# A change to a kernel

A Trainium2 kernel in raw Bass. Each change is traced through the code before it is run; then its result is given, and at the end why.

## The inputs

From the reference program:

~~~python
D_MODEL = 1024
BATCH = 1
SEQ = 256
DEPTH = 2
RMS_EPS = 1e-6
ROPE_THETA = 500000.0
Q_BLOCK = 128
A_HEADS = 8
A_KV_HEADS = 2
A_HEAD_DIM = 64
A_ROT = A_HEAD_DIM // 4
IDX_HEADS = 8
IDX_DIM = 32
IDX_ROT = IDX_DIM // 4
IDX_TOPK_MAX = 256
SC_W = 512
SC_KERNEL = 3
GM_W = 512
GM_GROUPS = 4
GM_GROUP_W = GM_W // GM_GROUPS
GM_CHUNK = 128
M_DINNER = 512
M_HEAD_DIM = 64
M_HEADS = M_DINNER // M_HEAD_DIM
M_GROUPS = 2
M_STATE = 64
M_CONV = 4
M_CHUNK = 128
M_BC = M_GROUPS * M_STATE
M_XBC = M_DINNER + 2 * M_BC
N_BRANCH = 4
BRANCH_W = 512
N_EXPERTS = 16
N_EXPERT_GROUPS = 4
EXPERTS_PER_GROUP = N_EXPERTS // N_EXPERT_GROUPS
TOP_K = 2
D_FF_EXPERT = 512
A_Q = A_HEADS * A_HEAD_DIM
A_KV = A_KV_HEADS * A_HEAD_DIM
IDX_Q = IDX_HEADS * IDX_DIM
IN_SPLITS = (A_Q, A_KV, A_KV, IDX_Q, IDX_DIM, IDX_HEADS,
             SC_W, SC_W, SC_W,
             2 * GM_W,
             M_DINNER, M_XBC, M_HEADS,
             N_BRANCH * D_MODEL)
IN_COLS = sum(IN_SPLITS)
~~~

The reference program's inputs, by name, type and shape:

~~~text
x: float32 [1, 256, 1024]
c: float32 [1, 1024]
positions: int32 [1, 256]
ada_w: float32 [2, 1024, 6144]
ada_b: float32 [2, 6144]
norm1_g: float32 [2, 1024]
w_in: float32 [2, 1024, 9008]
q_norm_g: float32 [2, 64]
k_norm_g: float32 [2, 64]
sc_conv_w: float32 [2, 3, 512]
g_v_norm_g: float32 [2, 512]
g_spatial_w: float32 [2, 4, 128, 128]
g_spatial_b: float32 [2, 4, 128]
m_conv_w: float32 [2, 4, 768]
m_conv_b: float32 [2, 768]
m_dt_bias: float32 [2, 8]
m_a_log: float32 [2, 8]
m_d: float32 [2, 8]
m_norm_g: float32 [2, 512]
w_branch: float32 [2, 4, 512, 1024]
w_out: float32 [2, 1024, 1024]
norm2_g: float32 [2, 1024]
router_w: float32 [1024, 16]
router_bias: float32 [16]
exp_w_gate: float32 [2, 16, 1024, 512]
exp_w_up: float32 [2, 16, 1024, 512]
exp_w_down: float32 [2, 16, 512, 1024]
~~~

## The kernel

This version passes the check below. Parts that the changes do not touch are left out, as marked.

~~~python
import math
from contextlib import ExitStack
import numpy as np
import concourse.bass as bass
from concourse import mybir
F32 = mybir.dt.float32
F32R = mybir.dt.float32r
I32 = mybir.dt.int32
ALU = mybir.AluOpType
ACT = mybir.ActivationFunctionType
AX_X = mybir.AxisListType.X
P = 128
D_MODEL, SEQ, DEPTH = 1024, 256, 2
TT = SEQ // P
KD = D_MODEL // P
W = 512
HK = KD // 2
# ... lines 18 to 33 left out
for _name, _n in (("norm1", KD), ("norm2", KD), ("adab", 6 * KD), ("scw", SC_K * CT), ("gvg", CT),
# ... lines 35 to 72 left out
PARTS = [3 if n == "B" else 2 if n == "C" or n[:2] == "b0" else 1 for n, _ in UNITS]
# ... lines 74 to 76 left out
PROJ_JOBS = ["C", "B", "A", "xbc", "gv", "z", "gu", "scc", "scx", "scb"]
PROJ_JOBS += [f"g{i}{j}" for i in BRANCH_ORDER for j in range(2)]
S_JOBS = ["h1_0", "h1_1", "qiT", "kiT"]
# ... lines 80 to 83 left out
S_JOBS += [f"rows{k}" for k in range(0, KD, 2)]
V_JOBS = ["h1_2", "h1_3", "wsT"]
# ... lines 86 to 95 left out
V_JOBS += ["h2_2", "h2_3", "router", "count", "place"] + [f"rows{k}" for k in range(1, KD, 2)] + ["back12", "back3", "pad"]
# ... lines 97 to 104 left out
NPJ, NSJ, NVJ = len(PROJ_JOBS), len(S_JOBS), len(V_JOBS)
# ... lines 106 to 112 left out
def hybrid_trunk(nc, x, c, positions, ada_w, ada_b, norm1_g, w_in, q_norm_g, k_norm_g, sc_conv_w,
# ... lines 114 to 117 left out
    with ctx:
        place = {}
        def sb(name, shape, dt=F32):
            place[name] = (nc.sbuf_base + 31) // 32 * 32
            return ctx.enter_context(nc.sbuf_tensor(name, [P] + shape, dt))
        def part_of(whole, name, word, shape, dt=F32R):
            return nc.alloc_sbuf_tensor_at(name, [P] + shape, dt, offset=place[whole] + 4 * word)
        def sem(name):
            return ctx.enter_context(nc.semaphore(name))
        bank = ctx.enter_context(nc.psum_tensor("bank", [P, 8, W], F32))
# ... lines 128 to 130 left out
        hT = sb("hT", [KD, SEQ])
# ... lines 132 to 135 left out
        ident = sb("ident", [P])
        tri = sb("tri", [P])
        late = sb("late", [P])
        future = sb("future", [SEQ])
# ... lines 140 to 142 left out
        c_raw = sb("c_raw", [KD])
        mod_sum = sb("mod_sum", [2, 2 * KD])
        pcol = sb("pcol", [P])
        cact = sb("cact", [KD])
# ... lines 147 to 149 left out
        rw = sb("rw", [KD, NE])
# ... lines 151 to 156 left out
        modc = sb("modc", [2, 2, KD])
# ... lines 158 to 225 left out
        h_low = part_of("hT", "h_low", 0, [KD, SEQ])
        h_high = part_of("ada_buf", "h_high", 0, [KD, SEQ])
        h1_high = [part_of("P_sb", "h1_high0", 0, [HK, SEQ]), part_of("P_sb", "h1_high1", 2048, [HK, SEQ])]
        h2_high = part_of("oT_gv", "h2_high", 0, [KD, SEQ])
        rw_parts = sb("rw_parts", [KD, 2 * NE], F32R)
# ... lines 231 to 237 left out
        words = iter((1024, 1024 + KD * ROWS, 1024 + 2 * KD * ROWS, 1024 + (2 * KD + TT) * ROWS))
        at = next(words)
        rowsT = part_of("bd_qt", "rowsT", at, [KD, ROWS], F32)
        rows_low = part_of("bd_qt", "rows_low", at, [KD, ROWS])
        rows_high = part_of("bd_qt", "rows_high", next(words), [KD, ROWS])
        pick = part_of("bd_qt", "pick", next(words), [TT, ROWS])
        back = part_of("bd_qt", "back", next(words), [3, SEQ], F32)
        assert place["bd_qt"] + 4 * (1024 + (2 * KD + TT) * ROWS + 3 * SEQ) <= mixer_end
# ... lines 246 to 256 left out
        first_loaded, first_used = [sem(f"first_loaded{k}") for k in range(KD)], sem("first_used")
        c_in = sem("c_in")
        acc_ready, acc_used = sem("acc_ready"), sem("acc_used")
        proj_evac = sem("proj_evac")
# ... lines 261 to 264 left out
        dve_step, CTd_ready = sem("dve_step"), sem("CTd_ready")
# ... lines 266 to 292 left out
        columns_in = sem("columns_in")
# ... lines 294 to 314 left out
        def ps(name):
            if name in S_JOBS:
                return bank[:, 6 + S_JOBS.index(name) % 2, :]
            return bank[:, 4 + V_JOBS.index(name) % 2, :]
        def pj(name):
            b = 2 * (PROJ_JOBS.index(name) % 2)
            return bank[:, b:b + 2, :]
        block = ctx.enter_context(nc.Block())
        @block.sync
        def _(sp):
# ... lines 325 to 342 left out
            for k in range(3, KD):
                load_first(k)
            load_rows(sp, 0)
            for l in range(DEPTH):
# ... lines 347 to 350 left out
                for n, (name, h) in enumerate(UNITS):
# ... lines 352 to 354 left out
                    if l == 0 and n < RING:
                        sp.wait_ge(first_used, n + 1)
# ... lines 357 to 405 left out
        def _(pool):
# ... lines 407 to 413 left out
            for tile, val in ((ident, 0.0), (tri, 1.0), (late, 0.0), (future, 0.0), (ones, 1.0)):
# ... lines 415 to 420 left out
            pool.affine_select(out=ident[:, :], in_=ident[:, :], compare_op=ALU.not_equal, fill=1.0,
# ... lines 422 to 426 left out
            pool.affine_select(out=future[:, :], in_=future[:, :], compare_op=ALU.is_ge, fill=-BIG,
# ... lines 428 to 468 left out
        def _(pe):
            mm, tr = nc.tensor.matmul, nc.tensor.transpose
            pe.sem_inc(proj_evac, 2)
# ... lines 472 to 475 left out
            def chunk_columns(b, c0, acc):
                for q in range(4):
                    last = mm(b[:, c0 + q:c0 + q + 1], acc[:, q * P:q * P + P], ones[:, 0:1], start=True, stop=True)
                return last
            for l in range(DEPTH):
                done = {"proj": 0, "s": 0, "v": 0, "unit": 0}
                NJ = {"proj": NPJ, "s": NSJ, "v": NVJ}
                JOBS = {"proj": PROJ_JOBS, "s": S_JOBS, "v": V_JOBS}
                EVAC = {"proj": proj_evac, "s": s_evac, "v": v_evac}
                def begin(kind, name):
                    assert JOBS[kind][done[kind]] == name, (name, JOBS[kind][done[kind]])
                    pe.wait_ge(EVAC[kind], l * NJ[kind] + done[kind] + 1)
                    done[kind] += 1
                    return pj(name) if kind == "proj" else ps(name)
                def parts(n, slot):
                    if isinstance(n, int) and HIGHS <= n < GATE0:
                        pe.wait_ge(w_split_pool, l * N_POOL + n - HIGHS + 1)
                    elif isinstance(n, int) and n < HIGHS:
                        pe.wait_ge(w_split, l * N_DVE + n + 1)
                    else:
                        pe.wait_ge(w_split, l * N_DVE + n - N_POOL + 1)
                    high = mixer_high[n] if isinstance(n, int) and n < MOE0 else w_high[slot % HIGHS]
                    return high[:, :, :], w_low[:, slot, :, :]
                def split_unit():
                    n = done["unit"]
                    done["unit"] += 1
                    return parts(n, n % RING)
                def exact_mm(out_, lhs, rhs, start, stop):
                    (lh, ll), (rh, rl) = lhs, rhs
                    mm(out_, lh, rh, start=start, stop=False, skip_group_check=True)
                    mm(out_, lh, rl, start=False, stop=False, skip_group_check=True)
                    return mm(out_, ll, rh, start=False, stop=stop, skip_group_check=True)
                def h_early(kk):
                    return h_high[:, kk, :], h_low[:, kk, :]
                def h_late(kk):
                    return h1_high[kk // HK][:, kk % HK, :], h_low[:, kk, :]
                def tok_project(out2, w, h, c0, n, hs, shared=False, first=None, tiles=range(TT)):
                    for t in tiles:
                        for k in range(HK):
                            last = exact_mm(out2[t], [part[:, t * P:t * P + P] for part in hs(HK * h + k)],
                                            [part[:, k, c0:c0 + n] for part in w],
                                            h == 0 and k == 0 and not (shared and t), h == 1 and k == HK - 1)
                        if first is not None and t == 0:
                            last.then_inc(first, 1)
                    return last
                def chan_project(b, w, h, c0, tiles, hs):
                    for m in tiles:
                        for k in range(HK):
                            last = exact_mm(b[:, m // 2, (m % 2) * SEQ:(m % 2) * SEQ + SEQ],
                                            [part[:, k, c0 + m * P:c0 + m * P + P] for part in w], hs(HK * h + k),
                                            h == 0 and k == 0 and m % 2 == 0, h == 1 and k == HK - 1)
                    return last
                def tok_job(name, n=W, hs=h_early):
                    b = begin("proj", name)
                    for h in range(2):
                        tok_project([b[:, t, 0:n] for t in range(TT)], split_unit(), h, 0, n, hs).then_inc(units_read, 1)
                def chan_job(name):
                    b = begin("proj", name)
                    for h in range(2):
                        chan_project(b, split_unit(), h, 0, range(CT), h_early).then_inc(units_read, 1)
                def modulate_transposes(norm):
                    for q in range(4):
                        b = begin("s" if q < 2 else "v", f"h{norm}_{q}")
                        for k in range(2):
                            for t in range(TT):
                                last = tr(b[:, (k * TT + t) * P:(k * TT + t + 1) * P],
                                          merged[:, t, (2 * q + k) * P:(2 * q + k + 1) * P], ident[:, :])
                        last.then_inc(s_ready if q < 2 else v_ready, 1)
                def mod_columns(name, n):
                    b = begin("v", name)
                    for i in range(2):
                        pe.wait_ge(acc_ready, l * GATE_CHUNKS + n + i + 2)
                        chunk_columns(b, 4 * i, ada_acc[:, (n + i) % 2, :]).then_inc(acc_used, 1)
                def mod_row(name, n):
                    b = begin("v", name)
                    pe.wait_ge(acc_ready, l * GATE_CHUNKS + n + 2)
                    mm(b[:, :], ones[:, :], ada_acc[:, n % 2, :], start=True, stop=True).then_inc(acc_used, 1)
                def layer_columns(layer):
                    pe.wait_ge(prow_in, (layer + 1) * (8 * 16))
                    tr(bank[:, 3, 0:PROWS], prow[0:PROWS, :], ident[0:PROWS, 0:PROWS])
                    pe.wait_ge(sums_ready, layer + 1)
                    for n in range(ADA_0):
# ... lines 558 to 569 stand in the diff
                    pe.wait_ge(h_split, l * 2 + h + 1)
                    w = split_unit()
                    tok_project([b[:, 0, t * 256:t * 256 + 256] for t in range(TT)], w, h, 0, 256, h_early, True)
                    chan_project(b[:, 1:2, :], w, h, 256, range(2), h_early).then_inc(units_read, 1)
                tok_job("B", SMALL)
                tok_job("A")
                b_xbc = begin("proj", "xbc")
                chan_project(b_xbc, split_unit(), 0, 0, range(CT), h_early).then_inc(units_read, 1)
                pe.wait_ge(idx_rope, l + 1)
                b = begin("s", "qiT")
                for g in range(2):
                    for t in range(TT):
                        last = tr(b[:, (g * TT + t) * P:(g * TT + t + 1) * P],
                                  qik[:, t, 4 * g:4 * g + 4, :].rearrange("p h d -> p (h d)"), ident[:, :])
                last.then_inc(s_ready, 1)
                b = begin("s", "kiT")
                for t in range(TT):
                    last = tr(b[:, t * P:t * P + P], kirep[:, t, :, :].rearrange("p r d -> p (r d)"), ident[:, :])
                last.then_inc(s_ready, 1)
                chan_project(b_xbc, split_unit(), 1, 0, range(CT), h_early).then_inc(units_read, 1)
                tok_job("gv")
                def dots(t, g):
                    ns = (t + 1) * P
                    for u in range(2):
                        b = begin("s", f"dot{t}{g}{u}")
                        mm(b[:, 0:2 * ns].rearrange("p (h s) -> p h s", h=2), qiT[:, g, t * P:t * P + P],
                           kiTd[:, 2 * u:2 * u + 2, 0:ns], start=True, stop=True).then_inc(s_ready, 1)
                pe.wait_ge(s_evac, l * NSJ + S_JOBS.index("kiT") + 1 + 2)
                dots(0, 0)
                b_z = begin("proj", "z")
                z_out = [b_z[:, t, :] for t in range(TT)]
                tok_project(z_out, split_unit(), 0, 0, W, h_early).then_inc(units_read, 1)
                dots(0, 1)
                w = split_unit()
                tok_project(z_out, w, 1, 0, W, h_early, tiles=(0,))
                dots(1, 0)
                tok_project(z_out, w, 1, 0, W, h_early, tiles=(1,)).then_inc(units_read, 1)
                dots(1, 1)
                pe.wait_ge(wsraw_in, (l + 1) * 16)
                b = begin("v", "wsT")
                for g in range(GG):
                    last = tr(b[:, g * P:g * P + P], wsraw[:, g, :], ident[:, :])
                last.then_inc(v_ready, 1)
                b_gu = begin("proj", "gu")
                chan_project(b_gu, split_unit(), 0, 0, range(CT), h_early).then_inc(units_read, 1)
                pe.wait_ge(qk_roped, l + 1)
                for half in range(2):
                    b = begin("s", f"qT{half}")
                    for i in range(2):
                        for t in range(TT):
                            o = (2 * half + i) * 2
                            last = tr(b[:, (i * TT + t) * P:(i * TT + t + 1) * P],
                                      qk[:, t, o:o + 2, :].rearrange("p h d -> p (h d)"), ident[:, :])
                    last.then_inc(s_ready, 1)
                b = begin("s", "kT")
                for t in range(TT):
                    last = tr(b[:, t * P:t * P + P], qk[:, t, AH:AH + 2, :].rearrange("p h d -> p (h d)"),
                              ident[:, :])
                last.then_inc(s_ready, 1)
                chan_project(b_gu, split_unit(), 1, 0, range(CT), h_early).then_inc(units_read, 1)
                def logits(t, pair):
                    ns = (t + 1) * P
                    for i in (2 * pair, 2 * pair + 1):
                        b = begin("v", f"lg{t}{i}")
                        mm(b[:, 0:2 * ns].rearrange("p (h s) -> p h s", h=2), qT[:, i, t * P:t * P + P],
                           kTd[:, :, 0:ns], start=True, stop=True).then_inc(v_ready, 1)
                pe.wait_ge(s_evac, l * NSJ + S_JOBS.index("kT") + 1 + 2)
                logits(0, 0)
                b_scc = begin("proj", "scc")
                chan_project(b_scc, split_unit(), 0, 0, range(CT), h_early).then_inc(units_read, 1)
                logits(0, 1)
                w = split_unit()
                chan_project(b_scc, w, 1, 0, range(0, 2), h_early)
                logits(1, 0)
                chan_project(b_scc, w, 1, 0, range(2, CT), h_early).then_inc(units_read, 1)
                logits(1, 1)
                b_scx = begin("proj", "scx")
                chan_project(b_scx, split_unit(), 0, 0, range(CT), h_early).then_inc(units_read, 1)
                pe.wait_ge(silu_ready, l + 1)
                for t in range(TT):
                    b = begin("s", f"xs{t}")
                    for m in range(CT):
                        last = tr(b[:, m * P:m * P + P], xbcT[:, m, t * P:t * P + P], ident[:, :])
                    last.then_inc(s_ready, 1)
                b = begin("s", "Bt")
                tr(b[:, 0:P], xbcT[:, 4, 0:P], ident[:, :]).then_inc(s_ready, 1)
# ... lines 656 to 658 left out
                mm(b[:, 0:16], tri[:, :], da, start=True, stop=True)
                mm(b[:, 16:32], ones[:, :], da, start=True, stop=True).then_inc(v_ready, 1)
                chan_project(b_scx, split_unit(), 1, 0, range(CT), h_early).then_inc(units_read, 1)
                pe.wait_ge(p_ready, l + 1)
                for i in range(4):
                    for u in range(2):
                        hd = i + 4 * u
                        b = begin("s", f"PT{i}{'ab'[u]}")
                        tr(b[:, 0:P], P_sb[:, hd, 0:P], ident[:, :])
                        tr(b[:, P:2 * P], P_sb[:, hd, P:2 * P], ident[:, :])
                        tr(b[:, 2 * P:3 * P], P_sb[:, hd, 2 * P:3 * P], ident[:, :]).then_inc(s_ready, 1)
# ... lines 670 to 672 left out
                    last = chan_project(b_scb, w, 0, 0, (i,), h_early)
                    if i == CT - 1:
                        last.then_inc(units_read, 1)
                    b = begin("s", f"PV{i}")
                    pe.wait_ge(s_evac, l * NSJ + S_JOBS.index(f"PT{i}b") + 1 + 2)
                    for u in range(2):
                        pt = PT[:, (i + 4 * u) * 3 * P:(i + 4 * u + 1) * 3 * P]
                        mm(b[:, u * SEQ:u * SEQ + SEQ], v_sb[:, 0, :], pt[:, 0:SEQ], start=(u == 0), stop=False,
                           skip_group_check=True)
                        last = mm(b[:, u * SEQ + P:u * SEQ + SEQ], v_sb[:, 1, :], pt[:, SEQ:3 * P], start=False,
                                  stop=True, skip_group_check=True)
                    last.then_inc(s_ready, 1)
                def cumulative(ch):
                    pe.wait_ge(R_ready, l * 2 + ch + 1)
                    for hh in range(2):
                        b = begin("v", f"ab{ch}{hh}")
                        mm(b[:, :], ones[:, :], scratch[:, ch * 1024 + hh * W:ch * 1024 + hh * W + W],
                           start=True, stop=True).then_inc(v_ready, 1)
                def chunk_output(ch):
                    b = begin("v", f"y{ch}")
                    pe.wait_ge(M_ready, l * 2 + ch + 1)
                    for hd in range(MH):
                        last = mm(b[:, hd * MP:hd * MP + MP], M_sb[:, hd, :], xdt[:, ch, hd * MP:hd * MP + MP],
                                  start=True, stop=True)
                    last.then_inc(v_ready, 1)
                cumulative(0)
                b = begin("s", "scT")
                pe.wait_ge(CTd_ready, l + 1)
                for c2 in range(TT):
                    last = mm(b[:, c2 * 256:c2 * 256 + 256].rearrange("p (g s) -> p g s", g=2),
                              xbcT[:, 4, c2 * P:c2 * P + P], CTd[:, :, c2 * P:c2 * P + P], start=True, stop=True)
                last.then_inc(s_ready, 1)
                chan_project(b_scb, split_unit(), 1, 0, range(CT), h_early).then_inc(units_read, 1)
                chunk_output(0)
                b = begin("s", "states")
                pe.wait_ge(ssd_in, l + 1)
                mm(b[:, :], Btok[:, :], xdtd[:, :], start=True, stop=True).then_inc(s_ready, 1)
                cumulative(1)
                b_g = begin("proj", "g10")
                g_out = [b_g[:, t, :] for t in range(TT)]
                tok_project(g_out, split_unit(), 0, 0, W, h_early).then_inc(units_read, 1)
                b = begin("v", "yoff")
                pe.wait_ge(s_evac, l * NSJ + S_JOBS.index("states") + 1 + 2)
                mm(b[:, :], xbcT[:, 5, P:2 * P], prevd[:, :], start=True, stop=True).then_inc(v_ready, 1)
                chunk_output(1)
                w = split_unit()
                tok_project(g_out, w, 1, 0, W, h_early, tiles=(0,))
                pe.wait_ge(gv_ready, l + 1)
                for q in range(2):
                    b = begin("v", f"mix{q}")
                    for g in range(2):
                        for ch in range(TT):
                            last = mm(b[:, (g * TT + ch) * P:(g * TT + ch + 1) * P],
                                      gv[:, ch, (2 * q + g) * P:(2 * q + g + 1) * P], wsT[:, 2 * q + g, :],
                                      start=True, stop=True)
                    last.then_inc(v_ready, 1)
                tok_project(g_out, w, 1, 0, W, h_early, tiles=(1,)).then_inc(units_read, 1)
                for n, (i, j) in enumerate(GATE_STEPS):
                    if i == 3 and j == 0:
                        pe.wait_ge(od_ready, l + 1)
                        for q in range(2):
                            b = begin("s", f"odT{q}")
                            for m in range(2):
                                for t in range(TT):
                                    last = tr(b[:, (m * TT + t) * P:(m * TT + t + 1) * P],
                                              y_sb[:, t, (2 * q + m) * P:(2 * q + m + 1) * P], ident[:, :])
                            last.then_inc(s_ready, 1)
                    if n == 1:
                        pe.wait_ge(h_moved, l + 1)
                    if n > 0:
                        tok_job(f"g{i}{j}", hs=h_late)
                    w = split_unit()
                    pe.wait_ge(o_split, l * NB + n // 2 + 1)
                    for t in range(TT):
                        b = begin("v", f"b{i}{j}{t}")
                        for k in range(CT):
                            ts = slice(t * P, t * P + P)
                            last = exact_mm(b[:, :], (o_high[:, k, ts], o_low[:, i, k, ts]),
                                            [part[:, k, :] for part in w], k == 0, k == CT - 1)
                        last.then_inc(units_read if t else v_ready, 1)
# ... lines 753 to 774 stand in the diff
                pe.wait_ge(rw_split, 2)
                for k in range(KD):
                    if k % HK == 0:
                        pe.wait_ge(h2_split, l * 2 + k // HK + 1)
                    mm(b[0:2 * NE, 0:SEQ], rw_parts[:, k, :], h2_high[:, k, :], start=k == 0, stop=False,
                       skip_group_check=True)
# ... lines 781 to 792 stand in the diff
                mm(b[:, 0:EG], ones[:, :], g1, start=False, stop=True, skip_group_check=True).then_inc(v_ready, 1)
                b = begin("v", "place")
# ... lines 795 to 800 stand in the diff
                    b = begin("sv"[k % 2], f"rows{k}")
                    for n, (part, t) in enumerate(((xn_high, 0), (xn_high, 1), (xn_low, 0), (xn_low, 1))):
                        last = mm(b[:, 0:ROWS], part[:, t, k * P:k * P + P], pick[:, t, :], start=n == 0, stop=n == 3,
                                  skip_group_check=True)
                    last.then_inc(v_ready if k % 2 else s_ready, 1)
                def backs():
                    b = begin("v", "back12")
                    for r in (1, 2):
                        for t in range(TT):
                            last = tr(b[0:CAPS[r], (r - 1) * SEQ + t * P:(r - 1) * SEQ + t * P + P],
                                      pick[:, t, ROW_AT[r]:ROW_AT[r] + CAPS[r]].bitcast(F32), ident[:, :])
                    last.then_inc(v_ready, 1)
                    b = begin("v", "back3")
                    for t in range(TT):
                        tr(b[0:CAPS[3], t * P:t * P + P], pick[:, t, ROW_AT[3]:ROW_AT[3] + CAPS[3]].bitcast(F32), ident[:, :])
                    pe.wait_ge(comb_ready, l + 1)
                    for r in (1, 2, 3):
                        c0 = SEQ + EPG * (r - 1)
                        for t in range(TT):
                            last = mm(b[0:CAPS[r], c0:c0 + EPG], pick[:, t, ROW_AT[r]:ROW_AT[r] + CAPS[r]].bitcast(F32),
                                      rk[:, 96 + EPG * t:96 + EPG * t + EPG], start=t == 0, stop=t == TT - 1,
                                      skip_group_check=True)
                    last.then_inc(v_ready, 1)
                    if "pad" in V_JOBS:
                        begin("v", "pad")
                def dense_project(b0, n):
                    for h in range(2):
                        w = parts(MOE0 + n + h, (n + h) % RING)
                        chan_project(bank[:, b0:b0 + 2, :], w, h, 0, range(CT), h_moe).then_inc(units_read, 1)
                def dense_down(e):
                    pe.wait_ge(hid_ready, l * NE + e + 1)
                    pe.wait_ge(dense_used, l * DENSE + e + 1)
                    for j in range(2):
                        n = down_unit(e) + j
                        w = parts(MOE0 + n, n % RING)
                        for t in range(TT):
                            for k in range(CT):
                                last = exact_mm(bank[:, 4 + 2 * t + j, :],
                                                [part[:, k, t * P:t * P + P] for part in (hid_high, hid_low)],
                                                [part[:, k, :] for part in w], k == 0, k == CT - 1)
                        last.then_inc(units_read, 1)
                def rows_half(b, n, h, r):
                    w = parts(MOE0 + n + h, (n + h) % RING)
                    rs = slice(ROW_AT[r], ROW_AT[r] + CAPS[r])
                    for k in range(HK):
                        kk = HK * h + k
                        last = exact_mm(bank[0:CAPS[r], b, :], (rows_high[:, kk, rs], rows_low[:, kk, rs]),
                                        [part[:, k, :] for part in w], kk == 0, kk == KD - 1)
                    last.then_inc(units_read, 1)
                def turn_hidden(e):
                    n = CAPS[e // EPG]
                    pe.wait_ge(hid_made, l * NE + e + 2)
                    for m in range(CT):
                        last = tr(bank[:, 1, m * P:m * P + n], hid_rows[0:n, m * P:m * P + P], ident[0:n, 0:n])
                    last.then_inc(hidT_in, 1)
                def rows_down(e):
                    r = e // EPG
                    n = CAPS[r]
                    pe.wait_ge(hid_ready, l * NE + e + 1)
                    if e % EPG == 0:
                        pe.wait_ge(dense_used, l * DENSE + DENSE + 1)
                        if r > 1:
                            pe.wait_ge(sum_ready, l * 4 + r - 1)
                    for j in range(2):
                        u = down_unit(e) + j
                        w = parts(MOE0 + u, u % RING)
                        for k in range(CT):
                            last = exact_mm(bank[0:n, 4 + j, :], (hidT_high[:, k, 0:n], hidT_low[:, k, 0:n]),
                                            [part[:, k, :] for part in w], e % EPG == 0 and k == 0,
                                            e % EPG == EPG - 1 and k == CT - 1)
                        last.then_inc(units_read, 1)
                def send_back(r, t, j, b):
                    n = CAPS[r]
# ... lines 874 to 879 stand in the diff
                        pe.wait_ge(silu_done, l * NE + e)
                    if r == 0:
                        dense_project(0, gate_unit(e))
                        if e == 0:
                            backs()
                        pe.wait_ge(hid_made, l * NE + e + 1)
                        dense_project(2, up_unit(e))
                    else:
                        if e == DENSE:
                            pe.wait_ge(rows_ready, l + 1)
                        rows_half(0, gate_unit(e), 0, r)
                        if e > DENSE:
                            turn_hidden(e - 1)
                        rows_half(0, gate_unit(e), 1, r)
                        pe.wait_ge(hid_made, l * NE + e + 1)
                        for h in range(2):
                            rows_half(2, up_unit(e), h, r)
                    if e == DENSE + 2:
                        pe.wait_ge(sums_ready, l + 2)
                        pe.wait_ge(dense_used, l * DENSE + DENSE + 1)
                        for j in range(2):
                            last = mm(bank[:, 6 + j, :], ones[:, :], ada_sums[:, j * W:j * W + W], start=True, stop=True)
                        last.then_inc(gate2_ready, 1)
                    if e == DENSE + 4 and l < DEPTH - 1:
                        layer_columns(l + 1)
                    if r > 1 and e % EPG in (1, 2):
                        gone, t = r - 1, e % EPG - 1
                        pe.wait_ge(sum_ready, l * 4 + gone)
                        pe.wait_ge(gate2_used, l + 1)
                        if gone + t > 1:
                            pe.wait_ge(back_used, l * 4 + 2 * (gone - 1) + t)
                        for j in range(2):
                            send_back(gone, t, j, 6 + j)
                    if e == 1:
                        pe.wait_ge(s_evac, (l + 1) * NSJ + 2)
                        pe.wait_ge(v_evac, (l + 1) * NVJ + 2)
                    if e > 0:
                        (dense_down if e <= DENSE else rows_down)(e - 1)
                turn_hidden(NE - 1)
                rows_down(NE - 1)
                pe.wait_ge(back_used, l * 4 + 4)
                for j in range(2):
                    pe.wait_ge(sum_ready, l * 4 + 3 + j)
                    for t in range(TT):
                        send_back(3, t, j, 6 + t if j == 0 else t)
        @block.scalar
        def _(act):
            A = nc.scalar.activation
            act.wait_ge(c_in, 16)
            A(cact[:, :], c_raw[:, :], ACT.Silu).then_inc(cact_ready, 1)
            act.wait_ge(angles_ready, 1)
            A(rope[:, :, :, :], ang[:, :, :, :], ACT.Sin).then_inc(rope_ready, 1)
            act.wait_ge(x_in, 16)
            for l in range(DEPTH):
                seen = {"s": 0, "proj": 0}
                def round_expert_unit(n):
                    act.wait_ge(slot_loaded[n % RING],
                                l * (16 * SLOT_L[n % RING]) + 16 * (SLOT_MIX[n % RING] + n // RING + 1))
                    act.wait_ge(units_read, l * UNITS_L + MOE0 + (n - HIGHS + 1 if n >= HIGHS else 0) + RING)
                    A(w_high[n % HIGHS][:, :, :], ring[:, n % RING, :, :], ACT.Copy).then_inc(w_rounded, 1)
                def round_mixer(n, layer=l):
                    cols = columns_of(n)
                    act.wait_ge(slot_loaded[n % RING], layer * (16 * SLOT_L[n % RING]) + 16 * LANDED[n])
                    if LAST_IN[n] is not None:
                        act.wait_ge(units_read, layer * UNITS_L + LAST_IN[n] + 1 + RING)
                    A(mixer_high[n][:, :, cols], ring[:, n % RING, :, cols], ACT.Copy).then_inc(w_rounded, 1)
                def round_after(name):
                    round_mixer(ROUND_AFTER[name])
                def round_branch(i):
                    A(o_high[:, :, :], oT[:, i, :, :], ACT.Copy).then_inc(o_rounded, 1)
                def job(kind, name):
                    if name in ROUND_BEFORE:
                        round_mixer(ROUND_BEFORE[name])
                    jobs = S_JOBS if kind == "s" else PROJ_JOBS
                    assert jobs[seen[kind]] == name, (name, jobs[seen[kind]])
                    seen[kind] += 1
                    if kind == "s":
                        act.wait_ge(s_ready, l * NSJ + seen[kind])
                    else:
                        act.wait_ge(units_read, l * UNITS_L + UNITS.index((name, 1)) + 1 + RING)
# ... lines 960 to 990 left out
                def modulate(norm):
                    act.wait_ge(modc_ready, l * 2 + norm)
                    for q in range(2):
                        b = job("s", f"h{norm}_{q}")
# ... lines 995 to 1013 left out
                copy(xbc[:, 4:6, M_K - 1:], b[:, 1, :].rearrange("p (m s) -> p m s", m=2)).then_inc(proj_evac, 1)
# ... lines 1015 to 1020 left out
                copy(qk[:, :, AH:AH + 2, :], b[:, :, 0:AG * AD].rearrange("p t (g d) -> p t g d", g=AG)
                     ).then_inc(proj_evac, 1)
# ... lines 1023 to 1027 left out
                last.then_inc(proj_evac, 1)
# ... lines 1029 to 1043 left out
                copy(xbc[:, 0:4, M_K - 1:], b[:, :, :].rearrange("p b (m s) -> p (b m) s", m=2)
                     ).then_inc(proj_evac, 1)
                round_after("xbc")
                b = job("proj", "gv")
                A(gv, b[:, :, :], ACT.Gelu).then_inc(proj_evac, 1)
# ... lines 1049 to 1061 left out
                act.wait_ge(proj_evac, l * NPJ + PROJ_JOBS.index("gv") + 1 + 2)
# ... lines 1063 to 1067 left out
                A(z_sb, b[:, :, :], ACT.Silu).then_inc(proj_evac, 1)
# ... lines 1069 to 1083 left out
                A(uT[:, :, :], b[:, :, :].rearrange("p b (m s) -> p (b m) s", m=2), ACT.Gelu).then_inc(proj_evac, 1)
# ... lines 1085 to 1132 left out
                copy(scb, b[:, :, :].rearrange("p b (m s) -> p (b m) s", m=2)).then_inc(proj_evac, 1)
# ... lines 1134 to 1150 left out
                for n, (i, j) in enumerate(GATE_STEPS):
# ... lines 1152 to 1168 left out
                    A(gsig[j], b[:, :, :], ACT.Sigmoid).then_inc(proj_evac, 1)
# ... lines 1170 to 1192 left out
                for k in range(0, KD, 2):
# ... lines 1194 to 1196 left out
                def silu_gate(e):
                    act.wait_ge(units_read, l * UNITS_L + MOE0 + gate_unit(e) + 2 + RING)
                    act.wait_ge(hid_made, l * NE + e + 1)
                    if e < DENSE:
                        A(sg.rearrange("p (b m) s -> p b (m s)", b=2), bank[:, 0:2, :], ACT.Silu).then_inc(silu_done, 1)
                    else:
                        n = CAPS[e // EPG]
                        A(sg_rows[0:n, :], bank[0:n, 0, :], ACT.Silu).then_inc(silu_done, 1)
                def round_hidden(e):
# ... lines 1206 to 1208 left out
                    else:
                        n = CAPS[e // EPG]
                        act.wait_ge(hidT_in, l * (NE - DENSE) + e - DENSE + 1)
                        A(hidT_high[:, :, 0:n], bank[:, 1, :].rearrange("p (m s) -> p m s", m=CT)[:, :, 0:n], ACT.Copy
# ... lines 1213 to 1216 left out
                act.wait_ge(v_evac, l * NVJ + V_JOBS.index(f"rows{KD - 1}") + 1 + 2)
# ... lines 1218 to 1235 left out
        def _(dve):
# ... lines 1237 to 1264 left out
            def weigh_first(k):
                acc = ada_sums[:, (MOE_CHUNKS - ADA_0) * W:]
                dve.wait_ge(first_loaded[k], 16)
                if k == 0:
                    dve.wait_ge(cact_ready, 1)
                    V.tensor_scalar(acc, first_w[0], cact[:, 0:1], None, ALU.mult).then_inc(first_used, 1)
                else:
                    dve.wait_ge(first_used, k)
                    V.scalar_tensor_tensor(out=acc, in0=first_w[k], scalar=cact[:, k:k + 1], in1=acc,
                                           op0=ALU.mult, op1=ALU.add).then_inc(first_used, 1)
# ... lines 1275 to 1304 left out
            for k in range(KD - 3):
# ... lines 1306 to 1310 left out
            for l in range(DEPTH):
# ... lines 1312 to 1345 left out
                def mod_cols(norm, layer):
                    a0 = (0 if norm == 1 else 3) * KD
                    step(V.tensor_tensor(modc[:, norm - 1, 1, :], mod_sum[:, norm - 1, 0:KD], col("adab", a0, KD),
                                         ALU.add))
                    step(V.tensor_tensor(modc[:, norm - 1, 0, :], mod_sum[:, norm - 1, KD:], col("adab", a0 + KD, KD),
                                         ALU.add))
                    settle()
                    V.scalar_tensor_tensor(out=modc[:, norm - 1, 0, :], in0=modc[:, norm - 1, 0, :], scalar=1.0,
                                           in1=col(f"norm{norm}", 0, KD), op0=ALU.add, op1=ALU.mult
                                           ).then_inc(modc_ready, 1)
                    dve.wait_ge(modc_ready, layer * 2 + norm)
                def modulate(norm):
                    for q in range(2, 4):
                        b = job(f"h{norm}_{q}")
# ... lines 1360 to 1365 left out
                def take_columns(layer):
                    dve.wait_ge(columns_in, layer + 1)
                    step(V.tensor_copy(mod_sum[:, 0, :], bank[:, 3, PROWS:PROWS + 2 * KD]))
                    V.tensor_copy(pcol[:, 0:PROWS], bank[:, 3, 0:PROWS]).then_inc(pcol_ready, 1)
# ... lines 1370 to 1372 left out
                if l == 0:
                    mean(1, 0)
                    weigh_first(KD - 3)
                    weigh_first(KD - 2)
# ... lines 1377 to 1379 left out
                if l == 0:
                    weigh_first(KD - 1)
                    dve.wait_ge(first_used, KD)
# ... lines 1383 to 1409 left out
                dve.wait_ge(proj_evac, l * NPJ + 2 + 2)
# ... lines 1411 to 1421 left out
                dve.wait_ge(proj_evac, l * NPJ + 3 + 2)
# ... lines 1423 to 1442 left out
                causal = [future[:, P:2 * P], future[:, :]]
# ... lines 1444 to 1524 left out
                dve.wait_ge(proj_evac, l * NPJ + PROJ_JOBS.index("xbc") + 1 + 2)
# ... lines 1526 to 1572 left out
                V.tensor_tensor(cx[:, :, 2:], cx[:, :, 2:], scc, ALU.mult).then_inc(proj_evac, 2)
                dve.wait_ge(proj_evac, l * NPJ + PROJ_JOBS.index("scx") + 1 + 2)
# ... lines 1575 to 1635 left out
                dve.wait_ge(proj_evac, l * NPJ + PROJ_JOBS.index("scb") + 1 + 2)
# ... lines 1637 to 1649 left out
                dve.wait_ge(proj_evac, l * NPJ + PROJ_JOBS.index("gu") + 1 + 2)
# ... lines 1651 to 1659 left out
                dve.wait_ge(proj_evac, l * NPJ + PROJ_JOBS.index("z") + 1 + 2)
# ... lines 1661 to 1676 left out
                if l == 0:
                    V.tensor_tensor(fold[:, :], ident[:, 0:NE], ident[:, NE:2 * NE], ALU.add).then_inc(rw_split, 1)
# ... lines 1679 to 1681 left out
                def take_sums(name):
# ... lines 1683 to 1689 left out
                    else:
                        part = {"mod67": 0, "mod89": 1}[name]
                        V.tensor_copy(mod_sum[:, 1, part * KD:part * KD + KD], b[:, 0:KD]).then_inc(v_evac, 1)
                for n, (i, j) in enumerate(GATE_STEPS):
# ... lines 1694 to 1696 left out
                    dve.wait_ge(proj_evac, l * NPJ + PROJ_JOBS.index(f"g{i}{j}") + 1 + 2)
# ... lines 1698 to 1757 left out
                def hidden(e):
                    dve.wait_ge(silu_done, l * NE + e + 1)
                    dve.wait_ge(units_read, l * UNITS_L + MOE0 + up_unit(e) + 2 + RING)
                    if e < DENSE:
                        V.tensor_tensor(hid.rearrange("p (b m) s -> p b (m s)", b=2),
                                        sg.rearrange("p (b m) s -> p b (m s)", b=2), bank[:, 2:4, :], ALU.mult
                                        ).then_inc(hid_made, 1)
                    else:
                        r, n = e // EPG, CAPS[e // EPG]
                        V.scalar_tensor_tensor(out=hid_rows[0:n, :], in0=sg_rows[0:n, :],
                                               scalar=slot_w[0:n, r - 1, e % EPG:e % EPG + 1], in1=bank[0:n, 2, :],
                                               op0=ALU.mult, op1=ALU.mult).then_inc(hid_made, 1)
                def split_hidden(e):
# ... lines 1771 to 1773 left out
                    else:
                        n = CAPS[e // EPG]
                        V.tensor_tensor(hidT_low[:, :, 0:n], bank[:, 1, :].rearrange("p (m s) -> p m s", m=CT)[:, :, 0:n],
                                        hidT_high[:, :, 0:n], ALU.subtract).then_inc(hid_ready, 1)
                def add_dense(e):
                    dve.wait_ge(units_read, l * UNITS_L + MOE0 + down_unit(e) + 2 + RING)
                    for t in range(TT):
                        o = merged[:, t, :].rearrange("p (b n) -> p b n", b=2)
                        of = bank[:, 4 + 2 * t:6 + 2 * t, :]
# ... lines 1783 to 1789 left out
                def gate_sum(r, c0, c1):
                    n = CAPS[r]
                    V.tensor_tensor(group_sum[0:n, c0:c1], bank[0:n, 4:6, :].rearrange("p b n -> p (b n)")[:, c0:c1],
                                    gate_bc[0:n, 1, c0:c1], ALU.mult).then_inc(sum_ready, 1)
                def add_back(r, t):
                    dve.wait_ge(back_in, l * 12 + 4 * (r - 1) + 2 * t + 2)
                    V.tensor_tensor(x_sb[:, t, :], x_sb[:, t, :], bank[:, 6:8, :].rearrange("p b n -> p (b n)"),
# ... lines 1797 to 1884 left out
                for k in range(1, KD, 2):
# ... lines 1886 to 1936 left out
                for e in range(1, NE):
# ... lines 1938 to 1973 left out
                    if e == DENSE + 2:
                        dve.wait_ge(gate2_ready, l + 1)
                        V.tensor_tensor(gate_bc[:, 1, :], gate_bc[:, 1, :],
                                        bank[:, 6:8, :].rearrange("p b n -> p (b n)"), ALU.add).then_inc(gate2_used, 1)
# ... lines 1978 to 1987 left out
                for j in range(2):
                    half = slice(j * W, j * W + W)
                    for t in range(TT):
                        dve.wait_ge(back_in, l * 12 + 8 + 2 * j + t + 1)
                        V.tensor_tensor(x_sb[:, t, half], x_sb[:, t, half], bank[:, 6 + t if j == 0 else t, :], ALU.add
# ... lines 1993 to 2018 left out
~~~

## The check

Each version is built for the chip and then run in the instruction-level simulator with its race detector on. The run must end, and the outputs must be finite and agree with the reference within bounds. A version can fail by a data race, a semaphore race, a deadlock, NaN or inf, wrong values, a read of memory that it has not written, or a refusal by the build. The simulator fills memory that was never written with NaN and refuses most reads of bytes that still belong to an earlier tile. The race detector takes semaphore waits and drains, with what follows from them, as order. Queue order serves between TensorE's matmuls and transposes, except in the row-tile case below; on another engine it does not order a compute instruction's write after an earlier compute instruction's read, whatever the distance. It also counts as data races, when nothing orders them, two engines on one PSUM bank and 32-partition quadrant, reads included; two matmuls from different row tiles of one tiling mode into one bank and quadrant; and two Pool instructions in which different Q7 cores both read or both write the same 16 partitions, the cores being counted from each operand's start partition. A wait on an engine's compute instruction covers its earlier compute instructions. Most reads of SBUF or PSUM bytes last written under another tensor's name are refused, padding included.

## Change 1, to the kernel above

~~~diff
--- before.py
+++ after.py
@@ -558,12 +558,22 @@
                         c0 = (MOE_CHUNKS - ADA_0 + n) * W
                         last = chunk_columns(bank[:, 3, :], PROWS + 4 * n, ada_sums[:, c0:c0 + W])
                     last.then_inc(columns_in, 1)
+                def busy(n):
+                    for _ in range(n):
+                        mm(bank[:, 3, 0:SEQ], ident[:, :], future[:, :], start=True, stop=True)
                 if l > 0:
+                    busy(6)
                     pe.wait_ge(x_tile, l * 4)
+                else:
+                    pe.wait_ge(first_used, 5)
+                    busy(8)
                 pe.wait_ge(xn_ready, l * 5 + 2)
                 modulate_transposes(1)
                 if l == 0:
+                    pe.wait_ge(first_used, KD - 1)
+                    busy(5)
                     layer_columns(0)
+                    busy(8)
                     pe.wait_ge(pcol_ready, 2)
                 b = begin("proj", "C")
                 for h in range(2):
@@ -753,22 +763,28 @@
                     if n in SUM_OF_STEP:
                         name = SUM_OF_STEP[n]
                         (mod_row if name[0] == "g" else mod_columns)(name, BY_CHUNK[name] - (name[0] == "m"))
+                busy(4)
                 pe.wait_ge(merged_ready, l + 1)
                 for q in range(4):
+                    if q == 2:
+                        busy(2)
                     b = begin("s", f"mT{q}")
                     for k in range(2):
                         for t in range(TT):
                             last = tr(b[:, (k * TT + t) * P:(k * TT + t + 1) * P],
                                       merged[:, t, (2 * q + k) * P:(2 * q + k + 1) * P], ident[:, :])
                     last.then_inc(s_ready, 1)
+                busy(2)
                 pe.wait_ge(s_evac, l * NSJ + S_JOBS.index("mT3") + 1 + 2)
                 for j in range(2):
                     b2 = [begin("v", f"o{j}{t}") for t in range(TT)]
                     for h in range(2):
                         tok_project([b[:, :] for b in b2], split_unit(), h, 0, W, h_late,
                                     first=o_first if j == 1 and h == 1 else None).then_inc(units_read, 1)
+                busy(7)
                 pe.wait_ge(xn_ready, l * 5 + 5)
                 modulate_transposes(2)
+                busy(5)
                 def h_moe(kk):
                     return h2_high[:, kk, :], h_low[:, kk, :]
                 b = begin("v", "router")
@@ -781,12 +797,14 @@
                     last = mm(b[0:NE, 0:SEQ], rw_parts[:, k, 0:NE], h_low[:, k, :], start=False, stop=k == KD - 1,
                               skip_group_check=True)
                 last.then_inc(scoresT_in, 1)
+                busy(1)
                 pe.wait_ge(scoresT_ready, l + 1)
                 for t in range(TT):
                     last = mm(b[:, SEQ + t * NE:SEQ + t * NE + NE], scoresT[:, t * P:t * P + P], fold[0:2 * NE, :],
                               start=True, stop=True, skip_group_check=True)
                 last.then_inc(v_ready, 1)
                 b = begin("v", "count")
+                busy(6)
                 pe.wait_ge(gsel_ready, l + 1)
                 g0, g1 = rt1[:, 5, 0, 0:EG], rt1[:, 5, 1, 0:EG]
                 mm(b[:, 0:EG], ones[:, :], g0, start=True, stop=False, skip_group_check=True)
@@ -795,6 +813,7 @@
                 mm(b[:, 0:2 * EG].rearrange("p (t g) -> p t g", t=TT), tri[:, :], rt1[:, 5, :, 0:EG], start=True,
                    stop=False, skip_group_check=True)
                 mm(b[:, EG:2 * EG], ones[:, :], g0, start=False, stop=True, skip_group_check=True).then_inc(v_ready, 1)
+                busy(5)
                 pe.wait_ge(pick_ready, l + 1)
                 pe.wait_ge(xn_split, l + 1)
                 for k in range(KD):
@@ -874,6 +893,7 @@
                     mm(bank[:, b, :], back[0:n, r - 1, t * P:t * P + P], group_sum[0:n, j * W:j * W + W],
                        start=True, stop=True).then_inc(back_in, 1)
                 pe.wait_ge(proj_evac, (l + 1) * NPJ + 2)
+                busy(9)
                 for e in range(NE):
                     r = e // EPG
                     if e > 0:
~~~

### Trace

1. The diff, in order. All additions rest on `busy(n)`: n matmuls `mm(bank[:, 3, 0:SEQ], ident[:, :], future[:, :], start=True, stop=True)`, writing bank 3, columns 0 to 255, all 128 partitions, with no increment.
   - Layer start: `busy(6)` for l > 0 before `x_tile`; for l = 0 `first_used` >= 5 and `busy(8)`.
   - After `modulate_transposes(1)`, l = 0: `first_used` >= 7, `busy(5)`, `layer_columns(0)`, `busy(8)`, then the existing `pcol_ready` wait.
   - After the gate steps: `busy(4)` before `merged_ready`; `busy(2)` at q = 2; `busy(2)` after the mT jobs.
   - `busy(7)` after the o jobs, `busy(5)` after `modulate_transposes(2)`.
   - `busy(1)`, `busy(6)`, `busy(5)` around router, count and place.
   - `busy(9)` after the `proj_evac` wait ahead of the experts.

2. Operands of `busy`. `ident` is [P, 128] F32 and `future` is [P, 256] F32, both in SBUF. The output is 256 fp32 columns, 1024 bytes of a 2048-byte bank, so shape, memory and dtype are legal. Pool writes both through memset and `affine_select`. Whether the startup lines 472-475 make PE wait for the later of those Pool writes is left out; the verdict does not use it. Values are 0, 1 and -BIG; the product is finite if BIG is, and the result has no intended consumer.

3. Who else owns bank 3? `pj` gives banks `b = 2 * (index % 2)` and b+1, so odd-index jobs (B, xbc, z, scc, scb and every second gate) use banks 2 and 3. `layer_columns` uses bank 3 directly, and so does `take_columns` on VectorE. In the expert part `dense_project(2, ...)` uses banks 2 and 3, and `rows_half(2, ...)` uses bank 2. The s and v jobs use banks 6, 7 and 4, 5.

4. First site, l = 0: can `first_used` reach 5 and then 7? VectorE runs `for k in range(KD - 3)`, k = 0 to 4, giving 5 before its layer loop. It then runs `weigh_first(5)` and `weigh_first(6)`, giving 7, and later `weigh_first(7)` gives 8. Each printed increment waits on `first_loaded[k]` or an earlier `first_used`, with no printed PE dependence. The increments come from one engine in order, so each threshold has one meaning. No cycle appears, and bank 3 has no printed earlier user in layer 0.

5. Does `busy(5)` before `layer_columns(0)` damage anything? `layer_columns` writes its own columns afterwards with a transpose and with start=True matmuls. Both sides are TensorE; the PSUM page of the Trainium skill says matmuls complete in program order, so these writes land after the five. Nothing earlier in bank 3 is live. This site is sound.

6. The site after `layer_columns(0)`. The function writes `tr(bank[:, 3, 0:PROWS], ...)`, then `chunk_columns(bank[:, 3, :], PROWS + 4 * n, ...)` for n up to ADA_0 - 1, and ends with `last.then_inc(columns_in, 1)`. The values stay in bank 3 until VectorE takes them:
   `dve.wait_ge(columns_in, layer + 1)`, then `V.tensor_copy(mod_sum[:, 0, :], bank[:, 3, PROWS:PROWS + 2 * KD])` (16 columns) and `V.tensor_copy(pcol[:, 0:PROWS], bank[:, 3, 0:PROWS]).then_inc(pcol_ready, 1)`.
   PROWS is at most 128, because the transpose reads `prow[0:PROWS, :]`. The live range is therefore at most columns 0 to 143, wholly inside the 0 to 255 that `busy` writes.

7. Does anything hold the new `busy(8)` until those two reads finish? The PE stream is: last chunk matmul with its `columns_in` increment, eight matmuls into bank 3, then `pe.wait_ge(pcol_ready, 2)`. The wait showing that bank 3 was taken stands after the eight writes. The waits before them, `first_used` >= 7, `prow_in` and `sums_ready` >= 1, all concern events before `columns_in` = 1. VectorE cannot read until `columns_in` = 1, so no wait satisfied earlier can cover its reads. The first, fourth and eighth added matmuls are alike unordered against both copies. Queue order on PE says nothing about another engine.

8. Consequence: VectorE reads and TensorE writes the same partitions, columns and bank. The PSUM page of the Trainium skill calls a TensorE write against a VectorE read on one bank and quadrant a collision, and the check counts it as a data race. `mod_sum` and `pcol` could also receive future's entries in place of sums and parameter columns, so wrong values could follow, but the unordered pair itself exists on every schedule.

9. `busy(6)` at l = 1: is `take_columns(1)` finished? `layer_columns(1)` runs at e == DENSE + 4 of layer 0, and PE later waits on `hid_made`, `sum_ready` and `back_used`. The VectorE call site for layer 1 is in left-out lines, so this place stays undecided. The `layer` parameter allows a call inside the expert loop, which those later waits would cover.

10. `busy(4)` after the gate steps: the last gate job has index 17 with ten projections and eight gates, so it lives in banks 2 and 3, and `A(gsig[j], b[:, :, :], ACT.Sigmoid)` on ScalarE reads it. Among the printed waits of step n = 7 are `o_split` >= l * NB + 4 and `v_evac` for jobs two back, which name the previous step. Whether a sums job follows and closes it depends on the left-out `SUM_OF_STEP`. This is a possible second collision.

11. Later sites: by `s_evac` at mT3 ScalarE has passed its gate work in its own order, which covers `busy(2)` after mT3, `busy(7)`, both `busy(5)`, `busy(1)` and `busy(6)`. `busy(9)` stands behind `proj_evac` >= (l+1) * NPJ + 2, and `dense_project(2, ...)` later starts its own groups with start=True on the same engine. Those places hold. The `busy(2)` at q = 2 follows the begin of mT1 and shares step 10's exposure at most.

12. Weighing: no build refusal and no hang shows. The certain fault is met early in layer 0: the eight matmuls between `layer_columns(0)` and `pcol_ready` overwrite bank 3 with nothing ordering them against `take_columns(0)`. Steps 9 and 10 are only possible additions. The forecast is a data race on bank 3, with wrong values only as its consequence.

Verdict before the run: it fails with a data race (chance of passing: 3 in 100).

### Result

The version failed with a data race.

~~~text
PsumBankConflict: PSUM bank conflict (core 0): DVE READ(bank) and the earlier PE WRITE(bank) both use PSUM bank 3, partitions 0-31, and nothing orders them: the earlier instruction is PE instruction #54 and engine DVE is only synchronized with PE instructions through #46.
Prior Instruction I-1727 :  PE Matmult out=[dt.float32@bank_set+1536:[[4096, 128], [1, 256]]] in=[dt.float32@future_set:[[256, 128], [1, 256]], dt.float32@ident_set:[[128, 128], [1, 128]]] start_tensor_calc=True stop_tensor_calc=True tile_size=(128, 128) tile_position=(0, 0) 
Current Instruction I-11422 : DVE TensorCopy wait:S[columns_in]>=1 out=[dt.float32@mod_sum_set:[[32, 128], [1, 16]]] in=[dt.float32@bank_set+1650:[[4096, 128], [1, 16]]]  update:S[dve_step]++1
~~~

## Trying a fix

Steps 6 and 7 found this fault. The DVE copy at `bank_set+1650` takes `mod_sum` from bank 3, columns 114 to 129; PE instruction #54, I-1727, is a `busy` write at `bank_set+1536`, columns 0 to 255, beyond DVE's known #46. A repair needs a scratch bank without live data; bank 2 suits, and bank 0 suits step 10's places.

~~~diff
--- before.py
+++ after.py
@@ -559,7 +559,7 @@
                         last = chunk_columns(bank[:, 3, :], PROWS + 4 * n, ada_sums[:, c0:c0 + W])
                     last.then_inc(columns_in, 1)
-                def busy(n):
+                def busy(n, spare=2):
                     for _ in range(n):
-                        mm(bank[:, 3, 0:SEQ], ident[:, :], future[:, :], start=True, stop=True)
+                        mm(bank[:, spare, 0:SEQ], ident[:, :], future[:, :], start=True, stop=True)
                 if l > 0:
                     busy(6)
@@ -764,9 +764,9 @@
                         name = SUM_OF_STEP[n]
                         (mod_row if name[0] == "g" else mod_columns)(name, BY_CHUNK[name] - (name[0] == "m"))
-                busy(4)
+                busy(4, 0)
                 pe.wait_ge(merged_ready, l + 1)
                 for q in range(4):
                     if q == 2:
-                        busy(2)
+                        busy(2, 0)
                     b = begin("s", f"mT{q}")
                     for k in range(2):
~~~

Bank 2 has no printed user before job B in layer 0, and at layer 1 `turn_hidden(NE - 1)` has waited for its last reader. After the gates, bank 0's sigmoid of step 6 is likely covered through `v_evac` at step 7, while banks 2 and 3 may still be read. All matmul counts stay. The remaining risk is a left-out reader of bank 0 or 2; a pass is likely. Chance of passing: 88 in 100.

The patched version passed the check.

The run confirms that the patched version passes the check; it was not run on a chip. The patch cures the fault: the fillers before `pcol_ready` now write bank 2, and every `busy` call keeps its place and count, so nothing is given up. Moving `busy(4)` and the `busy(2)` at q = 2 to bank 0 rests on left-out evacuation lines. No run tested those two lines alone, so their need is not proven.

## Why change 1 failed

The deciding rule is from the check and the PSUM page of the Trainium skill: two engines on one bank and quadrant need an order, reads included. VectorE is released by `columns_in` alone. The earlier kernel went straight from that increment to the `pcol_ready` wait, with no write between.

A chip could be harmed too: where the accesses overlap in time the PSUM page gives a collision error and wrong read data, and the matmuls can replace `mod_sum` and `pcol` inputs outright.

The trace in hindsight. The forecast was right, by the right cause. Steps 6 and 7 decided it, and they hold. Step 11 is loose at one site: the `busy(2)` after the mT jobs stands before the printed `s_evac` wait for mT3, so that wait cannot cover it. Earlier waits can, among them the one in `begin` for mT3, which shows mT1 evacuated, and the one on `merged_ready`, if VectorE raises it after its printed `proj_evac` wait for the last gate job. The line that raises it is left out.

Step 9 rested on a left-out call site, and the result does not settle it. Step 10 rested on the left-out `SUM_OF_STEP`; no run shows that pair, so it stays likely at most. The patched version does not have it, because `busy(4, 0)` and `busy(2, 0)` keep off banks 2 and 3 there. Moving to bank 2 alone would not have covered it, since the last gate job uses both banks.

To carry over. When filler matmuls are added to keep TensorE busy, check at each site whether another engine may still have to read the target bank, above all between a producer's increment and the wait that shows its result was taken.
